# A change to a kernel

A Trainium2 kernel in Tile. Each change is traced through the code before it is run; then its result is given, and at the end why.

## The inputs

From the reference program:

~~~python
D_MODEL = 1024
BATCH = 1
SEQ = 2048
DEPTH = 1
D_MIX = D_MODEL
D_CONV = D_MIX // 2
CONV_GROUPS = 8
CONV_WIDTH = 3
D_DELTA = D_MIX - D_CONV
DN_HEADS = 4
DN_HEAD_DIM = D_DELTA // DN_HEADS
DN_CONV_WIDTH = 4
DN_CHUNK = 64
N_GROUPS = 4
EXPERTS_PER_GROUP = 8
N_EXPERTS = N_GROUPS * EXPERTS_PER_GROUP
TOP_K = 2
D_EXPERT = D_MODEL // 4
MOE_BLOCK = 128
LN_EPS = 1e-5
RMS_EPS = 1e-6
DEEP_ALPHA = (2 * DEPTH) ** 0.25
DEEP_BETA = (8 * DEPTH) ** -0.25
IN_SPLITS = [D_CONV, D_CONV, D_CONV, 3 * D_DELTA, D_DELTA, DN_HEADS, DN_HEADS]
D_IN = sum(IN_SPLITS)
kernel_name = "hymba_conv_gdn_hiermoe_deepnorm_adaln"
_drawn_inputs = setup_inputs
def setup_inputs(seed: int = 0) -> dict:
    key = jax.random.key(seed)
    ks = jax.random.split(key, 24)
    f32 = jnp.float32
    nrm = lambda k, shape, s: jax.random.normal(k, shape, f32) * s
    dt = jnp.exp(jax.random.uniform(ks[10], (DEPTH, DN_HEADS), f32, math.log(1e-3), math.log(1e-1)))
    return {
        "x": nrm(ks[0], (BATCH, SEQ, D_MODEL), 1.0),
        "c": nrm(ks[1], (BATCH, D_MODEL), 1.0),
        "w_ada": nrm(ks[2], (DEPTH, D_MODEL, 6 * D_MODEL), D_MODEL ** -0.5),
        "b_ada": nrm(ks[3], (DEPTH, 6 * D_MODEL), 0.01),
        "w_in": nrm(ks[4], (DEPTH, D_MODEL, D_IN), D_MODEL ** -0.5),
        "conv_w": nrm(ks[5], (DEPTH, CONV_WIDTH, D_CONV), CONV_WIDTH ** -0.5),
        "conv_norm_w": 1.0 + nrm(ks[6], (DEPTH, D_CONV), 0.01),
        "dn_conv_w": nrm(ks[7], (DEPTH, DN_CONV_WIDTH, 3 * D_DELTA), DN_CONV_WIDTH ** -0.5),
        "dn_A_log": jnp.log(jax.random.uniform(ks[8], (DEPTH, DN_HEADS), f32, 1.0, 16.0)),
        "dn_dt_bias": dt + jnp.log(-jnp.expm1(-dt)),
        "dn_norm_w": 1.0 + nrm(ks[9], (DEPTH, DN_HEAD_DIM), 0.01),
        "w_out": nrm(ks[11], (DEPTH, D_MIX, D_MODEL), D_MIX ** -0.5 * DEEP_BETA),
        "ln1_g": 1.0 + nrm(ks[12], (DEPTH, D_MODEL), 0.01),
        "ln1_b": nrm(ks[13], (DEPTH, D_MODEL), 0.01),
        "w_grp": nrm(ks[14], (DEPTH, D_MODEL, N_GROUPS), D_MODEL ** -0.5),
        "b_grp": nrm(ks[15], (DEPTH, N_GROUPS), 0.01),
        "w_exp": nrm(ks[16], (DEPTH, D_MODEL, N_EXPERTS), D_MODEL ** -0.5),
        "b_exp": nrm(ks[17], (DEPTH, N_EXPERTS), 0.01),
        "w_gate": nrm(ks[18], (DEPTH, N_EXPERTS, D_MODEL, D_EXPERT), D_MODEL ** -0.5),
        "w_up": nrm(ks[19], (DEPTH, N_EXPERTS, D_MODEL, D_EXPERT), D_MODEL ** -0.5),
        "w_down": nrm(ks[20], (DEPTH, N_EXPERTS, D_EXPERT, D_MODEL), D_EXPERT ** -0.5 * DEEP_BETA),
        "ln2_g": 1.0 + nrm(ks[21], (DEPTH, D_MODEL), 0.01),
        "ln2_b": nrm(ks[22], (DEPTH, D_MODEL), 0.01),
    }
def setup_inputs(seed=0):
    import zlib
    import numpy as np
    out = dict(_drawn_inputs(seed))
    spreads = {}
    factors = {'b_ada': 3.171,
     'conv_norm_w': 8.0,
     'dn_norm_w': 8.0,
     'ln1_g': 3.837,
     'ln1_b': 3.66,
     'b_grp': 33.462,
     'b_exp': 8.0,
     'ln2_g': 30.684,
     'ln2_b': 31.103}
    for name, (base, spread) in spreads.items():
        noise = np.random.default_rng([zlib.crc32(name.encode()), seed]).standard_normal(out[name].shape)
        drawn = base * np.exp(spread * noise) if base else spread * noise
        out[name] = __import__('jax').numpy.asarray(drawn.astype(out[name].dtype))
    for name, factor in factors.items():
        out[name] = (out[name] * factor).astype(out[name].dtype)
    return out
~~~

## The kernel

This version passes the check below. Parts that the changes do not touch are left out, as marked.

~~~python
from contextlib import ExitStack
import numpy as np
import concourse.bacc as bacc
import concourse.bass as bass
import concourse.tile as tile
from concourse import mybir
from concourse.bass_utils import run_bass_kernel_spmd
F32 = mybir.dt.float32
F32R = mybir.dt.float32r
I32 = mybir.dt.int32
U32 = mybir.dt.uint32
BF = mybir.dt.bfloat16
AF = mybir.ActivationFunctionType
OP = mybir.AluOpType
PSUM = bass.MemoryType.PSUM
DRAM = bass.MemoryType.DRAM
P = 128
D = 1024
SEQ = 2048
KD = D // P
# ... lines 21 to 39 left out
def dram(ap, offset, dims):
    return bass.AP(tensor=ap.tensor, offset=ap.offset + offset, ap=[list(d) for d in dims])
class Layer:
    def __init__(self, tc, ctx, I, out):
        self.tc, self.nc, self.I, self.out = tc, tc.nc, I, out
        self.ctx = ctx
        p = self.pool
        self.const = p(name="const", bufs=1)
# ... lines 48 to 64 stand in the diff
        self.mixc = p(name="mixc", bufs=1)
        self.small = p(name="small", bufs=4)
    def t16(self, shape, dt=F32, name="b16"):
        return self.big.tile(shape, dt, tag="b16", name=name)
    def t4(self, shape=(P, 1024), dt=F32, name="w4"):
        return self.wp.tile(list(shape), dt, tag="w4", name=name)
    def raw4(self, shape, name="raw"):
        return self.rawp.tile(list(shape), F32, tag="raw", name=name)
    def t2(self, shape=(P, 512), dt=F32, name="m2"):
        return self.mid.tile(list(shape), dt, tag="m2", name=name)
    def p2(self, shape=(P, 512), dt=F32, name="p2"):
        return self.pm.tile(list(shape), dt, tag="p2", name=name)
    def acc(self, name="acc"):
        return self.pacc.tile([P, 512], F32, tag="acc", name=name)
    def gps(self, name="gps"):
        return self.pgd.tile([P, 512], F32, tag="gps", name=name)
    def rsqrt(self, out, x, shape, tag="rs"):
        i = self.small.tile(list(shape), I32, tag=tag + "i", name="rsi")
        t = self.small.tile(list(shape), F32, tag=tag + "t", name="rst")
        for _ in self.newton(out, x, i, t):
            pass
    def newton(self, out, x, i, t):
# ... lines 87 to 91 left out
        for _ in range(3):
# ... lines 93 to 98 left out
    def consts(self):
        nc, c = self.nc, self.const
        mk = lambda n, s=(P, P), dt=F32: self.mixc.tile(list(s), dt, name=n)
        self.ident = c.tile([P, P], F32, name="ident")
        self.U = mk("U")
        self.ones = c.tile([P, P], F32, name="ones")
# ... lines 105 to 109 left out
        nc.vector.memset(self.ones, 1.0)
        one = self.ones
        def sel(out, in_, pattern, op, base, cm):
            g.affine_select(out, in_, pattern=pattern, compare_op=op, fill=0.0, base=base, channel_multiplier=cm)
        sel(self.ident, one, [[1, P]], OP.is_equal, 0, -1)
# ... lines 115 to 131 left out
    def columns(self, rows):
        nc = self.nc
        n = sum(k for _, _, k in rows)
        t = self.t2((P, P), name="rows_in")
        o = 0
        for ap, off, k in rows:
            self.load(t[o:o + k], dram(ap, off, [[P, k], [1, P]]))
            o += k
        ps = self.prt.tile([P, 512], F32, tag="rt", name="cols")
        nc.tensor.transpose(ps[:, 0:n], t[0:n], self.ident[0:n, 0:n])
        return ps
    def load_small(self):
        nc, I, c = self.nc, self.I, self.const
        ps = self.columns([(I["c"], 0, KD), (I["b_ada"], 0, 16)])
# ... lines 146 to 149 left out
    def load_small2(self):
        nc, I, c = self.nc, self.I, self.const
# ... lines 152 to 155 left out
        ps = self.columns([(I["dn_conv_w"], 0, 48), (I["conv_w"], 0, 12), (I["conv_norm_w"], 0, 4), (I["dn_norm_w"], 0, 1)])
# ... lines 157 to 161 left out
        self.ba_raw = self.mixc.tile([P, KD, 8], F32, name="ba_raw")
        self.load(self.ba_raw, dram(I["w_in"], 3584, [[3592, P], [P * 3592, KD], [1, 8]]))
        self.alog = c.tile([P, H], F32, name="alog")
        self.load(self.alog, dram(I["dn_A_log"], 0, [[0, P], [1, H]]))
        self.dtb = c.tile([P, H], F32, name="dtb")
        self.load(self.dtb, dram(I["dn_dt_bias"], 0, [[0, P], [1, H]]))
    def ada_load(self, p):
        w = {}
        for k in range(0, KD, 2):
            for sec in range(2):
                t = w[sec, k] = self.t2((P, 2, 256), name="ada_w")
                self.load(t, dram(self.I["w_ada"], k * P * 6144 + sec * D + p * 256, [[6144, P], [P * 6144, 2], [1, 256]]))
        return w
    def ada_part(self, p, w):
        nc, v = self.nc, self.nc.vector
        acc = self.xp.tile([P, 2, 256], F32, tag="x", name="ada_acc")
        for k in range(KD):
            sc = self.cact[:, k:k + 1]
            for sec in range(2):
                x = w[sec, k - k % 2][:, k % 2]
                if k == 0:
                    v.tensor_scalar(acc[:, sec], x, sc, None, op0=OP.mult)
                else:
                    v.scalar_tensor_tensor(acc[:, sec], x, sc, acc[:, sec], op0=OP.mult, op1=OP.add)
        ps = self.prt.tile([P, 512], F32, tag="rt", name="mod_ps")
        for j in range(4):
            nc.tensor.matmul(ps[:, j:j + 1], acc[:, j // 2, j % 2 * P:(j % 2 + 1) * P], self.ones[:, 0:1], start=True, stop=True)
# ... lines 189 to 192 left out
    def begin(self):
        nc = self.nc
        self.mod1 = self.const.tile([P, 16], F32, name="mod1")
        self.x0 = [self.t16([P, 4, D], name="x0") for _ in range(2)]
# ... lines 197 to 200 left out
        for p in range(4):
            for q in self.qs:
                if p == 0:
                    self.wq.append(self.load_w(self.wlist[q], keep=self.load))
                c = slice(p * 256, p * 256 + 256)
                self.load(self.x0[q][:, :, c], dram(self.I["x"], 4 * q * P * D + p * 256, [[D, P], [P * D, 4], [1, 256]]))
            if p == 2:
                self.load_small2()
            after = self.ada_load(p + 1) if p < 3 else None
            if p == 0:
                self.wq.append(self.load_w(self.wlist[2], keep=self.load))
                for w in self.wq:
                    for q in self.qs:
                        if len(self.begun) < BEGIN:
                            self.begun[id(w), q] = self.acc() if len(self.begun) < 3 else self.gps("acc2")
# ... lines 216 to 218 left out
            ada = after
# ... lines 220 to 226 left out
        for x in h:
            for _ in x:
                pass
        self.wq.append(self.load_w(self.wlist[3], keep=self.load))
    def product(self, ps, w, q, k):
        for n, (a, b) in enumerate(((w[0], self.hhi), (w[0], self.hlo), (w[1], self.hhi))):
            self.nc.tensor.matmul(ps, a[:, k, :], b[q][:, k, :], start=k + n == 0, stop=k == KD - 1 and n == 2)
    def ada_rest(self):
        nc, I = self.nc, self.I
        for sec in range(4):
            for n in range(2):
                c0 = 2048 + sec * D + n * 512
                acc = self.adp.tile([P, 512], F32, tag="acc", bufs=1, name="ada2_acc")
                for k in range(KD):
                    w = self.adp.tile([P, 512], F32, tag="w", name="ada2_w")
                    ld = nc.sync.dma_start(w, I["w_ada"][0, k * P:(k + 1) * P, c0:c0 + 512])
                    self.tc.keep_in_program_order(ld)
                    sc = self.cact[:, k:k + 1]
                    if k == 0:
                        nc.vector.tensor_scalar(acc, w, sc, None, op0=OP.mult)
                    else:
                        nc.vector.scalar_tensor_tensor(acc, w, sc, acc, op0=OP.mult, op1=OP.add)
                    yield
                yield
                b = self.adp.tile([1, 512], F32, tag="w", name="ada2_b")
                nc.sync.dma_start(b, dram(I["b_ada"], c0, [[1, 1], [1, 512]]))
                ps = self.gps("ada2_ps")
                nc.tensor.matmul(ps[0:1, :], self.ones[:, 0:1], acc, start=True, stop=True)
                nc.vector.tensor_tensor(b, ps[0:1, :], b, op=OP.add)
                nc.sync.dma_start(dram(self.d_mod, sec * D + n * 512, [[1, 1], [1, 512]]), b)
                yield
    def make_h(self, q):
# ... lines 259 to 263 left out
        for p in range(4):
            if first:
                x = self.x0[q][:, :, p * 256:p * 256 + 256]
            else:
                x = self.xp.tile([P, 4, 256], F32, tag="x", name="x_in")
                nc.sync.dma_start(x, dram(self.I["x"], 4 * q * P * D + p * 256, [[D, P], [P * D, 4], [1, 256]]))
            pt = []
            for d in range(2):
                ps = self.gps("xT") if first else self.acc("xT")
                for i in range(4):
                    nc.tensor.transpose(ps[:, i * P:(i + 1) * P], x[:, i, d * P:(d + 1) * P], self.ident)
                pt.append(ps)
            if first:
                yield
            for i, ps in enumerate(pt):
                d = 2 * p + i
                h = self.p2(name="hst")
# ... lines 281 to 288 left out
    def load_w(self, c0, n=P, keep=None):
        nc = self.nc
        raw = self.raw4((P, KD, n))
        (nc.sync.dma_start if keep is None else keep)(raw, dram(self.I["w_in"], c0, [[3592, P], [P * 3592, KD], [1, n]]))
        hi = self.t4((P, KD, n), F32R, name="w_hi")
        nc.scalar.activation(hi, raw, AF.Copy)
        lo = self.t4((P, KD, n), F32R, name="w_lo")
        (nc.vector if keep is None else nc.gpsimd).tensor_tensor(lo, raw, hi.bitcast(F32), op=OP.subtract)
        return hi, lo
    def next_w(self, c0):
        w = self.wq.pop(0) if self.wq else self.load_w(c0)
        assert self.wlist.pop(0) == c0
        if self.wlist and not self.wq:
            self.wq.append(self.load_w(self.wlist[0]))
        return w
    def proj(self, w, q):
        ps = self.begun.pop((id(w), q), None)
        if ps is None:
            ps = self.acc()
# ... lines 308 to 315 left out
    def beta_weights(self):
        nc, c = self.nc, self.const
        raw = self.ba_raw
        self.ba_st = self.mixc.tile([P, KD, 16], F32R, name="ba_st")
        nc.scalar.activation(self.ba_st[:, :, 0:8], raw, AF.Copy)
        nc.vector.tensor_tensor(self.ba_st[:, :, 8:16], raw, self.ba_st[:, :, 0:8].bitcast(F32), op=OP.subtract)
        self.ba_sel = c.tile([16, 8], F32, name="ba_sel")
        nc.vector.tensor_tensor(self.ba_sel, self.ident[0:16, 0:8], self.ident[0:16, 8:16], op=OP.add)
    def beta_gate(self, half):
# ... lines 325 to 327 left out
        st = self.ba_st
        pt = self.gps("ba_t")
        for q in self.qs:
            ps = self.acc()
            n = 0
            for k in range(KD):
                for b in (self.hhi, self.hlo):
                    nc.tensor.matmul(ps[:16, :], st[:, k, :], b[q][:, k, :], start=n == 0, stop=n == 2 * KD - 1)
                    n += 1
            s = self.p2(name="ba_s")
# ... lines 338 to 375 left out
    def qkv_tile(self, j):
        nc = self.nc
        w = self.next_w(1536 + j * P)
        for q in self.qs:
            ps = yield from self.proj(w, q)
            st = self.stg.tile([P, 516], F32, tag="st", name="st4")
# ... lines 382 to 404 left out
    def conv_group(self, j):
# ... lines 406 to 409 left out
        for q in self.qs:
# ... lines 411 to 414 left out
            st = self.stg.tile([P, 516], F32, tag="st", name="st3")
# ... lines 416 to 432 left out
            self.later.append(lambda y=y, cs=cs, shi=shi, slo=slo, q=q: self.conv_norm(j, q, y, cs, shi, slo))
    def conv_norm(self, j, q, y, cs, shi, slo):
        nc = self.nc
        pn = self.acc("pn")
# ... lines 437 to 445 left out
    def load_heads(self, j0, ci, name):
        t = self.t2((P, H, P), name=name)
        q, o = divmod(ci, 4)
        self.nc.sync.dma_start(t, dram(self.qkvT[q], j0 * P * QW + o * P, [[QW, P], [P * QW, H], [1, P]]))
        return t
    def gdn_consts(self):
        c = self.mixc
# ... lines 453 to 459 left out
    def gdn_a(self, ci):
# ... lines 461 to 465 left out
        for h in range(H):
            nc.tensor.transpose(pk[:, h * P:(h + 1) * P], kT[:, h], self.ident)
        for h in range(H):
            nc.tensor.transpose(pq[:, h * P:(h + 1) * P], qT[:, h], self.ident)
# ... lines 470 to 489 left out
        for h in range(H):
            nc.tensor.transpose(pv[:, h * P:(h + 1) * P], vT[:, h], self.ident)
# ... lines 492 to 496 left out
        for i, gg in enumerate((self.ghi.bitcast(F32), self.glo)):
            gu = self.t2((P, H, P), F32R, name="gu")
            nc.gpsimd.tensor_tensor(gu, self.U[:, None, :].to_broadcast([P, H, P]),
                                    gg[:, ci, :, None].to_broadcast([P, H, P]), op=OP.mult)
# ... lines 501 to 517 left out
    def heads_of(self, src, ci):
        grp, c8 = divmod(ci, 8)
        return dram(src[grp], c8 * H * P * P, [[P, P], [P * P, H], [1, P]])
    def zero_blocks(self):
# ... lines 522 to 524 left out
        for t in self.d_T:
            self.tc.keep_in_program_order(
                nc.sync.dma_start(dram(t, 0, [[4096, P], [512, 8], [1, 512]]), z[:, None, :].to_broadcast([P, 8, 512])))
    def gdn_inv(self, grp):
        nc = self.nc
        Nd = self.invp.tile([P, 32, 32], F32, tag="inv", name="Nd")
        blocks = lambda t, d: dram(t[grp], d * 32 * (P + 1), [[P * P, 32], [P, 32], [1, 32]])
        for d in range(4):
            nc.sync.dma_start(Nd[32 * d:32 * d + 32], blocks(self.d_N, d))
        T = self.invp.tile([P, 32, 32], F32, tag="inv", name="Tinv")
# ... lines 535 to 538 left out
        for i in range(31, 0, -1):
            n = 32 - i
            a = Nd[:, 0:i, i:i + 1].to_broadcast([P, i, n])
            b = T[:, i:i + 1, i:32].to_broadcast([P, i, n])
# ... lines 543 to 548 left out
        for _ in range(3):
            yield
        blk = lambda t, d: t[32 * d:32 * d + 32]
        for sd, fields in enumerate((((Nd, 2), (T, 3), (Nd, 0), (T, 2)), ((Nd, 0), (T, 1), (Nd, 1), (T, 3)))):
            for f, (t, d) in enumerate(fields):
                nc.gpsimd.dma_start(dram(self.d_op[grp], sd * 32 * 4096 + f * 32, [[128, 32], [4096, 32], [1, 32]]), blk(t, d))
# ... lines 555 to 558 left out
        self.bdn, self.bdz = (self.invp.tile([P, 2, 4, P], F32, tag="inv", name=n) for n in ("bdn", "bdz"))
        for t in (self.bdn, self.bdz):
            nc.gpsimd.memset(t, 0.0)
    def gdn_merge(self, c0):
# ... lines 563 to 567 left out
        at = lambda t, gg, row, col, n: dram(t, (g0 + gg) * P * P + row * P + col, [[P, n], [2 * P * P, 4], [1, n]])
# ... lines 569 to 571 left out
        for o, gg, pr in quarter:
            nc.sync.dma_start(op[o:o + 32], dram(self.d_op[grp], (1 - pr) * 32 * 4096 + (g0 + gg) * 128, [[4096, 32], [256, 4], [1, 128]]))
# ... lines 574 to 619 left out
    def gdn_b(self, ci):
# ... lines 621 to 679 left out
        q, off = divmod(ci, 4)
        nc.sync.dma_start(sz, dram(self.szT[q], off * P, [[QW, P], [P * QW, H], [1, P]]))
        yield
        pT = self.gps("oT")
        for h in range(H):
            nc.tensor.transpose(pT[:, h * P:(h + 1) * P], o[:, h], self.ident)
        nc.vector.scalar_tensor_tensor(fl(sz), pT, self.dnw, fl(sz), op0=OP.mult, op1=OP.mult)
        nc.sync.dma_start(dram(self.yT[q], 4 * P * QW + off * P, [[QW, P], [P * QW, H], [1, P]]), sz)
        yield
    def scratch(self):
# ... lines 690 to 695 left out
        self.d_mod = mk("d_mod", (4, D))
# ... lines 697 to 702 left out
    def row(self, t, ap, off):
        return self.nc.sync.dma_start(t, dram(ap, off, [[0, P], [1, D]]))
    def mix_setup(self):
        nc, I = self.nc, self.I
        g, v = nc.gpsimd, nc.vector
        rows = self.t16([P, 4, D], name="rows")
        lg, lb, s2, h2 = (rows[:, i] for i in range(4))
# ... lines 710 to 715 stand in the diff
            v.scalar_tensor_tensor(s2, s2, 1.0, lg, op0=OP.add, op1=OP.mult)
            g.tensor_tensor(h2, h2, t, op=OP.add)
            self.nc.scalar.activation(lg, lg, AF.Copy, scale=ALPHA)
            self.nc.scalar.activation(lb, lb, AF.Copy, scale=ALPHA)
        return fold
    def load_wout(self):
        nc, I = self.nc, self.I
        g1 = self.xp.tile([P, D], F32, tag="x", name="gate1")
        self.row(g1, self.d_mod, 0)
        self.wo = []
        for n in range(2):
# ... lines 727 to 729 left out
            for k in range(0, KD, 2):
                r = self.raw4((P, 2, 512), name="wo_raw")
                nc.sync.dma_start(r, dram(I["w_out"], k * P * D + n * 512, [[D, P], [P * D, 2], [1, 512]]))
                nc.gpsimd.tensor_tensor(r, r, g1[:, None, c].to_broadcast([P, 2, 512]), op=OP.mult)
# ... lines 734 to 736 left out
            self.wo.append((hi, lo))
            while not self.second:
                yield
    def router_consts(self):
        nc, I, c = self.nc, self.I, self.mixc
        self.wr = c.tile([P, KD, 40], F32, name="wr")
        self.br = c.tile([P, 40], F32, name="br")
        nc.vector.memset(self.wr[:, :, 4:8], 0.0)
        nc.vector.memset(self.br[:, 4:8], -3.0e38)
        for a, n, w, b in ((0, 4, "w_grp", "b_grp"), (8, 32, "w_exp", "b_exp")):
            self.tc.keep_in_program_order(nc.sync.dma_start(self.wr[:, :, a:a + n], dram(I[w], 0, [[n, P], [n * P, KD], [1, n]])))
            self.tc.keep_in_program_order(nc.sync.dma_start(self.br[:, a:a + n], dram(I[b], 0, [[0, P], [1, n]])))
# ... lines 749 to 755 left out
        nc.gpsimd.affine_select(self.Us, self.ones, pattern=[[1, P]], compare_op=OP.is_gt, fill=0.0, base=0, channel_multiplier=-1)
# ... lines 757 to 764 left out
        self.entries = []
        e = self.t2((P, 512), I32, name="none")
        nc.gpsimd.memset(e, NONE)
        nc.sync.dma_start(dram(self.d_list, 0, [[2048, P], [512, 4], [1, 512]]), e[:, None, :].to_broadcast([P, 4, 512]))
    def mix_load(self, t):
        nc = self.nc
        q, off = divmod(t, 4)
        raw = self.raw4((P, KD, P), name="y_raw")
        nc.sync.dma_start(raw, dram(self.yT[q], off * P, [[QW, P], [P * QW, KD], [1, P]]))
        x = self.xp.tile([P, D], F32, tag="x", name="x_t")
        nc.sync.dma_start(x, self.I["x"][0, t * P:(t + 1) * P, :])
        hi = self.t4((P, KD, P), F32R, name="y_hi")
        nc.scalar.activation(hi, raw, AF.Copy)
        lo = self.t4((P, KD, P), F32R, name="y_lo")
        nc.vector.tensor_tensor(lo, raw, hi.bitcast(F32), op=OP.subtract)
        self.ready[t] = hi, lo, x
    def mix_tile(self, t):
# ... lines 782 to 786 left out
        slots = ((0, 7), (1, 3)) if t % 2 else ((1, 1), (1, 5)) if 0 < t < NT - 2 else ((0, 3), (0, 7), (1, 3))
        for n in range(2):
            ps = self.acc("mix")
# ... lines 790 to 795 left out
            self.mix_sum(t, n, ps, x)
# ... lines 797 to 802 left out
        self.finish_x(t, x)
        def logits():
            self.logits(t, h)
            self.finish(t, h)
        self.later.append(logits)
        if t % 2:
            self.later += [lambda: self.route(t - 1), lambda: self.rank(t - 1)]
        if t == 0:
            self.later.insert(0, self.router_bias)
    def mix_product(self, ps, hi, lo, n, k):
        for i, (a, b) in enumerate(((hi, 0), (hi, 1), (lo, 0))):
            self.nc.tensor.matmul(ps, a[:, k, :], self.wo[n][b][:, k, :], start=k + i == 0, stop=k == KD - 1 and i == 2)
    def stats(self, t):
        sm = lambda n, w=1: self.small.tile([P, w], F32, tag="n_" + n, bufs=2, name=n)
        self.st_ = sm("st", 2), sm("nm"), sm("ssq"), sm("ve"), sm("hv"), sm("t"), self.small.tile([P, 1], I32, tag="n_i", bufs=2, name="rsi")
    def mix_sum(self, t, n, ps, x):
        xs = x[:, n * 512:(n + 1) * 512]
        self.nc.vector.scalar_tensor_tensor(xs, xs, ALPHA, ps, op0=OP.mult, op1=OP.add, accum_out=self.st_[0][:, n:n + 1])
    def center(self, t, x, lo, h, parts=1):
        nc, v = self.nc, self.nc.vector
        st, nm, ssq = self.st_[:3]
        v.tensor_scalar(nm, st[:, 0:1], st[:, 1:2], -1.0 / D, op0=OP.add, op1=OP.mult)
# ... lines 825 to 828 left out
    def ln_root(self, t):
# ... lines 830 to 838 left out
        for _ in range(3):
            v.scalar_tensor_tensor(w, rs, hv, rs, op0=OP.mult, op1=OP.mult)
            v.scalar_tensor_tensor(rs, w, 1.5, rs, op0=OP.add, op1=OP.mult)
    def finish(self, t, h):
        self.nc.vector.scalar_tensor_tensor(h, h, self.roots[:, t:t + 1], self.B2, op0=OP.mult, op1=OP.add)
        self.nc.sync.dma_start(self.d_h2[t * P:(t + 1) * P, :], h)
    def finish_x(self, t, x):
        v = self.nc.vector
        v.scalar_tensor_tensor(x, x, self.means[t], self.Ga, op0=OP.add, op1=OP.mult)
        v.scalar_tensor_tensor(x, x, self.roots[:, t:t + 1], self.Ba, op0=OP.mult, op1=OP.add)
        self.nc.sync.dma_start(self.d_xa[t * P:(t + 1) * P, :], x)
    def last_tile(self):
        nc, v, t = self.nc, self.nc.vector, NT - 1
        hi, lo, x = self.ready.pop(t)
        x0, h0 = self.last
        assert not self.later
# ... lines 855 to 884 stand in the diff
        self.route(t, 1)
        self.rank_count(t, 1)
        self.rank_sums(1)
        self.rank_place(t, 1)
# ... lines 889 to 900 stand in the diff
        o = t % 2 * 40
        self.products_sum(self.pl[:, o:o + 40], self.products_turn(h))
    def products_turn(self, h):
        nc = self.nc
        hT = []
        for n in range(2):
            ps = self.acc("hT")
            for i in range(4):
                nc.tensor.transpose(ps[:, i * P:(i + 1) * P], h[:, (4 * n + i) * P:(4 * n + i + 1) * P], self.ident)
            s = self.p2(name="hTs")
            nc.scalar.activation(s, ps, AF.Copy)
            hT.append(s)
        return hT
    def products_sum(self, out, hT):
        for k in range(KD):
            self.nc.tensor.matmul(out, hT[k // 4][:, (k % 4) * P:(k % 4 + 1) * P], self.wr[:, k, :], start=k == 0, stop=k == KD - 1)
    def route(self, t, w=2):
        nc = self.nc
        v = nc.vector
        pl = self.pl
        X = mybir.AxisListType.X
        tl = lambda n, s, dt=F32: self.small.tile([P] + list(s), dt, tag="r_" + n, bufs=2 if n in ("ent", "pi", "ge", "d", "ew") else 1, name=n)
        sm = self.rs_ = lambda n, s, dt=F32: tl(n, (2,) + tuple(s[1:]), dt)[:, 0:w]
        lg = sm("lg", (2, 40))
        for j in range(w):
            v.scalar_tensor_tensor(lg[:, j], pl[:, 40 * j:40 * j + 40], self.roots[:, t + j:t + j + 1], self.br, op0=OP.mult, op1=OP.add)
# ... lines 927 to 938 left out
        v.tensor_tensor(oh, self.iota[:, None, 0:4].to_broadcast([P, w, 4]), gi[:, :, None].to_broadcast([P, w, 4]), op=OP.is_equal)
        t84 = sm("t84", (2, 8, 4))
        for j in range(w):
            v.tensor_tensor(t84[:, j], lg[:, j, 8:40].rearrange("p (g e) -> p e g", g=4), oh[:, j, None, :].to_broadcast([P, 8, 4]), op=OP.mult)
        el = sm("el", (2, 8))
        v.tensor_reduce(el, t84, axis=X, op=OP.add)
# ... lines 945 to 954 left out
        for j in range(w):
            nc.gpsimd.tensor_copy(ent[:, j, :, 0], self.tok[:, t + j, 0:1].to_broadcast([P, 2]))
# ... lines 957 to 963 left out
    def rank(self, t):
        self.rank_count(t)
        self.rank_sums()
        self.rank_place(t)
    def rank_count(self, t, w=2):
        v, sm = self.nc.vector, self.rs_
        ge = sm("ge", (2, 2))
        v.tensor_copy(ge, self.j8[:, :, 0:2])
        v.scalar_tensor_tensor(ge, ge, float(NG), self.gi[:, :, None].to_broadcast([P, w, 2]), op0=OP.mult, op1=OP.add)
        o = sm("o", (2, 2, 32))
        for j in range(w):
            v.tensor_tensor(o[:, j], self.iota[:, None, :].to_broadcast([P, 2, 32]), ge[:, j, :, None].to_broadcast([P, 2, 32]), op=OP.is_equal)
        ob = sm("ob", (2, 32), BF)
        v.tensor_tensor(ob, o[:, :, 0], o[:, :, 1], op=OP.add)
        self.picks = ge, o, ob
    def rank_sums(self, w=2):
        pr, ob, mm = self.pl[:, 128:224], self.picks[2], self.nc.tensor.matmul
        mm(pr[:, 0:32], self.Us, ob[:, 0], start=True, stop=True)
        if w == 2:
            mm(pr[:, 32:64], self.ob, ob[:, 0], start=True, stop=False)
            mm(pr[:, 32:64], self.Us, ob[:, 1], start=False, stop=True)
        mm(pr[:, 64:96], self.ob, ob[:, 0], start=True, stop=w == 1)
        if w == 2:
            mm(pr[:, 64:96], self.ob, ob[:, 1], start=False, stop=True)
    def rank_place(self, t, w=2):
        nc, v, sm, ent, pr = self.nc, self.nc.vector, self.rs_, self.ent, self.pl[:, 128:224]
        ge, o, ob = self.picks
        rk = sm("rk", (2, 32))
        v.tensor_tensor(rk, pr[:, 0:32 * w].rearrange("p (j c) -> p j c", j=w), self.base[:, None, :].to_broadcast([P, w, 32]), op=OP.add)
        v.tensor_tensor(self.base, self.base, pr[:, 64:96], op=OP.add)
        for j in range(w):
            v.tensor_tensor(o[:, j], o[:, j], rk[:, j, None, :].to_broadcast([P, 2, 32]), op=OP.mult)
        pos = sm("pos", (2, 2))
        v.tensor_reduce(pos, o, axis=mybir.AxisListType.X, op=OP.add)
        v.scalar_tensor_tensor(pos, ge, float(SEQ), pos, op0=OP.mult, op1=OP.add)
        pi = sm("pi", (2, 2), I32)
        self.chain.append(v.tensor_copy(pi, pos))
        for j in range(w):
            for k in range(2):
                i = nc.gpsimd.indirect_dma_start(out=self.d_list, out_offset=bass.IndirectOffsetOnAxis(ap=pi[:, j, k:k + 1], axis=0),
                                                 in_=ent[:, j, k, :], in_offset=None)
                self.apart(i, self.entries)
    def apart(self, i, others):
        for j in others:
            self.tc.declare_no_dep(i.ins, j.ins, reason="places of their own")
        others.append(i)
    def after(self, i, others):
        for j in others:
# ... lines 1012 to 1022 stand in the diff
        self.pk = p(name="pk", bufs=1, space=PSUM)
    def load_up(self, e):
# ... lines 1025 to 1031 stand in the diff
    def load_first(self):
        nc, I = self.nc, self.I
        self.w_up, self.w_dn, self.raw_up, self.raw_dn = {}, {}, {}, {}
        r = self.t16([P, KD, 512], name="gu_raw0")
        for i, w in enumerate(("w_gate", "w_up")):
            nc.sync.dma_start(r[:, :, i * DE:(i + 1) * DE], dram(I[w], 0, [[DE, P], [P * DE, KD], [1, DE]]))
        self.raw_up[0] = [r[:, k:k + 2] for k in range(0, KD, 2)]
        self.raw_up[1] = []
        for k in range(KD):
            r = self.t2((P, 1, 512), name="gu_raw1")
            for i, w in enumerate(("w_gate", "w_up")):
# ... lines 1043 to 1049 stand in the diff
        nc = self.nc
        hi = self.t16([P, KD, 512], F32R, name="gu_hi")
        lo = self.t16([P, KD, 512], F32R, name="gu_lo")
        self.w_up[e] = hi, lo
        raw = self.raw_up.pop(e)
        n = KD // len(raw)
        for k, r in enumerate(raw):
# ... lines 1057 to 1068 left out
    def gather(self, idx, hr):
        return self.nc.gpsimd.indirect_dma_start(out=hr, out_offset=None, in_=self.d_h2,
                                                 in_offset=bass.IndirectOffsetOnAxis(ap=idx[:, 0:1], axis=0),
                                                 bounds_check=SEQ - 1, oob_is_err=False)
    def blank(self, t):
        self.nc.scalar.activation(t, self.ones[:, None, :].to_broadcast([P, KD, P]), AF.Copy, scale=0.0)
    def turn(self, hr):
        for k in range(KD):
            self.nc.tensor.transpose(self.pTs[k // 4][:, k % 4], hr[:, k * P:(k + 1) * P], self.ident)
# ... lines 1078 to 1095 left out
    def hidden(self, ps, idx):
        nc = self.nc
        h = self.hp.tile([P, DE], F32, tag="hid", name="hid", bufs=2)
# ... lines 1099 to 1104 left out
    def hidden_turn(self, h):
        for k in range(2):
            self.nc.tensor.transpose(self.phs[:, k], h[:, k * P:(k + 1) * P], self.ident)
    def hidden_turned(self):
        nc, ps = self.nc, self.phs
# ... lines 1110 to 1112 left out
        nc.vector.tensor_tensor(lo, ps, hi.bitcast(F32), op=OP.subtract)
# ... lines 1114 to 1129 left out
    def scatter(self, y, idx, e=None):
        i = self.nc.gpsimd.indirect_dma_start(out=self.d_xa, out_offset=bass.IndirectOffsetOnAxis(ap=idx[:, 0:1], axis=0),
                                              in_=y, in_offset=None, bounds_check=SEQ - 1, oob_is_err=False, compute_op=OP.add)
        if e is not None:
# ... lines 1134 to 1136 left out
            self.scatters.append((e, i))
    def moe(self):
# ... lines 1139 to 1145 left out
        nc.vector.tensor_reduce(sets, two, axis=mybir.AxisListType.X, op=OP.add)
# ... lines 1147 to 1164 left out
        hr = [self.hrp.tile([P, D], F32, tag="hr", name="hr") for _ in range(2)]
        for t in hr + second:
            self.blank(t)
        idx = []
        for j in range(2):
            t = mc.tile([P, NE, 4], I32, name=f"idx{j}")
            idx.append(t)
# ... lines 1172 to 1181 stand in the diff
        pd = lambda e, j: [pds[(4 * e + 2 * j + n) % 3] for n in range(2)]
        def fetch(e, j):
            rows[e, j] = r = second[e % 2] if j else hr[e] if e < 2 else self.hrp.tile([P, D], F32, tag="hr", name="hr")
# ... lines 1185 to 1191 stand in the diff
            entries(j, 6, NE, self.entries + first)
        self.after(self.row(self.gate2, self.d_mod, 3 * D), first)
        self.load_up(3)
        def turned(e, j):
            xT[e, j] = self.turned(self.pTs)
        def act(e, j):
# ... lines 1198 to 1211 left out
        for e in range(NE):
# ... lines 1213 to 1216 left out
            if e + 2 < NE:
                self.load_down(e + 2)
            if e + 4 < NE:
                self.load_up(e + 4)
# ... lines 1221 to 1224 left out
            if e < last:
                gate_up(e, 0)
                for _ in range(3):
# ... lines 1228 to 1235 left out
                for _ in su:
                    pass
# ... lines 1238 to 1249 left out
            for _ in sd:
                pass
# ... lines 1252 to 1275 left out
    def overflow_plan(self):
        nc, mc = self.nc, self.mc
        v = nc.vector
        X = mybir.AxisListType.X
# ... lines 1280 to 1292 left out
        v.tensor_tensor(mt, self.base[:, :, None].to_broadcast([P, 32, 14]),
                        thr[:, None, :].to_broadcast([P, 32, 14]), op=OP.is_gt)
        yield
        v.tensor_reduce(ov, mt, axis=X, op=OP.add)
# ... lines 1297 to 1306 left out
        for n in range(2):
            c = slice(16 * n, 16 * n + 16)
            v.tensor_tensor(me, a[:, None, :].to_broadcast([P, 16, 32]), io[:, c, None].to_broadcast([P, 16, 32]), op=OP.is_le)
            yield
            v.tensor_reduce(eb[:, c], me, axis=X, op=OP.add)
            yield
            v.tensor_tensor(me, me, ov[:, None, :].to_broadcast([P, 16, 32]), op=OP.mult)
            yield
            v.tensor_reduce(pb[:, c], me, axis=X, op=OP.add)
# ... lines 1316 to 1330 left out
    def overflow(self):
        nc, tc, mc = self.nc, self.tc, self.mc
        most = mc.tile([1, 1], F32, name="most")
        nc.vector.tensor_reduce(most, self.base[0:1, :], axis=mybir.AxisListType.X, op=OP.max)
        some = mc.tile([1, 1], I32, name="some")
        nc.vector.tensor_scalar(some, most, 2.0 * P, None, op0=OP.is_gt)
        n = nc.values_load(some[0:1, 0:1], min_val=0, max_val=1)
        with tc.For_i(0, n, 1):
            for _ in self.overflow_plan():
                pass
            self.overflow_blocks()
    def overflow_blocks(self):
        nc, tc, I, g = self.nc, self.tc, self.I, self.nc.gpsimd
        n = nc.values_load(self.nov[0:1, 0:1], min_val=0, max_val=32)
        def rows(out, src, idx):
            g.indirect_dma_start(out=out, out_offset=None, in_=src, in_offset=bass.IndirectOffsetOnAxis(ap=idx, axis=0))
        with tc.For_i(0, n, 1):
            it = self.hp.tile([P, 2, KD], I32, tag="ovi", name="ovi", bufs=1)
            g.tensor_tensor(it[:, 0], self.koff, self.plan[:, 1, 0:1].to_broadcast([P, KD]), op=OP.add)
# ... lines 1350 to 1357 stand in the diff
            for k in range(2):
                rows(raw[2][:, k], dram(I["w_down"], 0, [[D, NE * DE], [1, D]]), it[:, 1, k:k + 1])
            self.raw_up["ov"], self.raw_dn["ov"] = [r[:, k:k + 2] for r in raw[:2] for k in (0, 2)], raw[2]
            for parts in (self.split_up("ov"), self.split_down("ov")):
                for _ in parts:
                    pass
            hr = self.yp.tile([P, D], F32, tag="y", name="ov_hr")
            self.blank(hr)
            self.gather(ent, hr)
            self.gate_up(self.turned(self.turn(hr)), self.w_up["ov"], self.pgs[0])
            hT = self.hidden_T(self.hidden(self.pgs[0], ent))
            self.down(hT, self.w_dn["ov"], self.pds[0:2])
            self.scatter(self.put(self.pds[0:2]), ent)
            t = self.hp.tile([P, 3, 32], I32, tag="ovs", name="ovs", bufs=1)
# ... lines 1372 to 1378 stand in the diff
    def tail(self):
        nc = self.nc
        g, b = self.g2b2
        v, act = nc.vector, nc.scalar
        junk, stats = (self.hrp.tile([P, D], F32, tag="hr", name=n) for n in ("junk", "stats"))
# ... lines 1384 to 1387 left out
        for i in range(NT // 4):
            x = self.t16([P, 4, D], name="tail_x")
            for j in range(4):
                t = 4 * i + j
                nc.sync.dma_start(x[:, j], self.d_xa[t * P:(t + 1) * P])
                xs.append(x[:, j])
        t, cols = 0, self.pgs[0]
        for n, nv in TAIL:
            f = stats[:, 64 * len(groups):64 * len(groups) + 64]
            c = cols[:, 16 * len(groups):16 * len(groups) + 16]
            groups.append((t, n, nv, f[:, 0:24].rearrange("p (i c k) -> p i c k", i=2, c=2),
# ... lines 1399 to 1401 left out
        def sums(p):
            for t, n, nv, st, mv, sm, sq, nm, nb, rs, ve, hv, w in groups[p:p + 1]:
                for i in range(nv, n):
                    act.activation(junk, xs[t + i], AF.Identity, accum_out=sm[:, i:i + 1])
        def squares(p):
            for t, n, nv, st, mv, sm, sq, nm, nb, rs, ve, hv, w in groups[p:p + 1]:
# ... lines 1408 to 1411 left out
        def moments(p):
            for t, n, nv, st, mv, sm, sq, nm, nb, rs, ve, hv, w in groups[p:p + 1]:
                for i in range(nv):
                    for c in range(2):
                        v.bn_stats(st[:, i, c], xs[t + i][:, c * 512:c * 512 + 512])
                        yield
                    v.bn_aggr(mv[:, i], st[:, i])
                v.tensor_scalar(nm[:, 0:nv], mv[:, 0:nv, 0], -1.0, None, op0=OP.mult)
                v.tensor_scalar(ve[:, 0:nv], mv[:, 0:nv, 1], LN_EPS, None, op0=OP.add)
        def scales(p):
            for t, n, nv, st, mv, sm, sq, nm, nb, rs, ve, hv, w in groups[p:p + 1]:
# ... lines 1423 to 1441 left out
        def normal(p):
            t, n, nv, st, mv, sm, sq, nm, nb, rs, ve, hv, w_ = groups[p]
            for i in range(n):
                act.activation(xs[t + i][:, TS:], xs[t + i][:, TS:], AF.Identity, scale=rs[:, i:i + 1], bias=nb[:, i:i + 1])
        def affine(p):
            t, n, nv, st, mv, sm, sq, nm, nb, rs, ve, hv, w_ = groups[p]
            for i in range(t, t + n):
# ... lines 1449 to 1453 left out
                nc.sync.dma_start(dram(self.out, i * P * D, [[D, P], [1, D]]), x)
        def run(*works):
            for w in works:
                for _ in w:
                    pass
# ... lines 1459 to 1464 left out
        for p in range(len(groups)):
# ... lines 1466 to 1470 left out
            for big, k in ((moments(p + 2), 2), (affine(p), 1 if p + 2 < len(groups) else 2)):
                for _ in big:
                    for _ in range(k):
                        next(small, None)
            run(small)
    def main(self):
        self.begin()
        for half in range(2):
# ... lines 1479 to 1493 left out
            self.sides.append([self.gdn(half), RA if half == 0 else RB])
            for j in range(4):
                if half == 0 and j == 1:
                    self.sides.append([self.ada_rest(), ADA])
                yield from self.z_tile(j)
            for j in range(4):
                if j == 2 and half == 0:
                    self.sides.append([self.make_h(2), MH2])
                n = 0
                for _ in self.conv_group(j):
                    n += 1
                    if half == 0 and (j, n) == (3, 13):
                        self.sides.append([self.make_h(3), MH3])
                    if half == 1 and (j, n) == (3, 1):
                        self.sides.append([self.load_wout(), WO])
# ... lines 1509 to 1518 left out
        for t in range(NT):
            while self.gdn_done <= min(t + 1, NT - 1):
                self.step(self.sides[0])
            if t == NT - 4:
                self.load_first()
            if t < NT - 1:
# ... lines 1525 to 1530 stand in the diff
    def gdn(self, half):
        c0 = 8 * half
        for c in range(8):
            yield from self.gdn_a(c0 + c)
        yield from self.gdn_inv(half)
# ... lines 1536 to 1546 left out
    def drive(self):
        self.sides, self.later, self.gdn_done = [], [], 0
        for _ in self.main():
            for x in list(self.sides):
                x.append(x.pop() if len(x) > 2 else 0.0)
                x[2] += x[1]
                while x[2] >= 1 and x in self.sides:
                    x[2] -= 1
                    self.step(x)
        while self.sides:
            self.step(self.sides[0])
# ... lines 1558 to 1563 stand in the diff
            self.load_small()
            self.gdn_consts()
            self.hhi, self.hlo, self.wq, cols = {}, {}, [], []
            for j in range(4):
                cols += [1536 + (4 + j) * P, 1536 + j * P, 1536 + (8 + j) * P]
            cols += [3072 + j * P for j in range(4)]
            for j in range(4):
# ... lines 1571 to 1577 stand in the diff
                self.moe()
            with self.tc.manual_schedule(engines={mybir.EngineType.SP}):
                self.tail()
def build(tc, I, out):
    with ExitStack() as ctx:
        Layer(tc, ctx, I, out).run()
def kernel(**inputs):
    nc = bacc.Bacc("TRN2", target_bir_lowering=False, num_devices=1)
    arrays, I = {}, {}
    for name, a in inputs.items():
        a = np.ascontiguousarray(a)
        arrays[f"in_{name}_dram"] = a
        I[name] = nc.dram_tensor(f"in_{name}_dram", a.shape, mybir.dt.from_np(a.dtype), kind="ExternalInput").ap()
    out = nc.dram_tensor("out_0_dram", (1, SEQ, D), F32, kind="ExternalOutput").ap()
    with tile.TileContext(nc) as tc:
        build(tc, I, out)
    r = run_bass_kernel_spmd(nc, [arrays], core_ids=[0])
    return r.results[0]["out_0_dram"]
~~~

## The check

Each version is built for the chip and then run in the instruction-level simulator with its race detector on. The run must end, and the outputs must be finite and agree with the reference within bounds. A version can fail by a data race, a semaphore race, a deadlock, NaN or inf, wrong values, a read of memory that it has not written, or a refusal by the build. The simulator fills memory that was never written with NaN and refuses most reads of bytes that still belong to an earlier tile. Tile gives a tile its slot at its first write; tiles of one tag take their slots in the order in which the code first writes them, while other ready work may be reordered; a deadlock over slots is found when the kernel is built.

## Change 1, to the kernel above

~~~diff
--- before.py
+++ after.py
@@ -48,17 +48,19 @@
         self.dr = p(name="dr", bufs=1, space=DRAM)
         self.big = p(name="big", bufs=6)
     def pool(self, stack=None, **k):
-        return (stack or self.ctx).enter_context(self.tc.tile_pool(**k))
+        return (stack or self.ctx).enter_context(self.tc.tile_pool(reuse_waits="tile", **k))
     def mixer_pools(self, st):
         p = lambda **k: self.pool(st, **k)
         self.pacc = p(name="pacc", bufs=3, space=PSUM)
         self.pgd = p(name="pgd", bufs=4, space=PSUM)
         self.prt = p(name="prt", bufs=1, space=PSUM)
-        self.adp = p(name="adp", bufs=2)
-        self.stg = p(name="stg", bufs=2)
-        self.invp = p(name="invp", bufs=2)
+        self.early = ExitStack()
+        q = lambda **k: self.pool(self.early, side="right", **k)
+        self.adp = q(name="adp", bufs=2)
+        self.stg = q(name="stg", bufs=2)
+        self.invp = q(name="invp", bufs=2)
+        self.rawp = q(name="rawp", bufs=2)
         self.wp = p(name="wp", bufs=6)
-        self.rawp = p(name="rawp", bufs=2)
         self.xp = p(name="xp", bufs=2)
         self.mid = p(name="mid", bufs=11)
         self.pm = p(name="pm", bufs=6)
@@ -710,6 +712,9 @@
         for t, ap, off in ((lg, I["ln1_g"], 0), (lb, I["ln1_b"], 0), (s2, self.d_mod, 2 * D), (h2, self.d_mod, D)):
             self.row(t, ap, off)
         self.Ga, self.Ba, self.G2, self.B2 = lg, lb, s2, h2
+        self.b2_rows = self.mixc.tile([P, P], F32, name="b2_rows")
+        for i, (ap, off) in enumerate(((self.d_mod, D), (self.d_mod, 2 * D), (I["ln1_b"], 0))):
+            nc.sync.dma_start(self.b2_rows[KD * i:KD * i + KD], dram(ap, off, [[P, KD], [1, P]]))
         def fold():
             t = self.raw4((P, D), name="rowt")
             v.scalar_tensor_tensor(t, s2, 1.0, lb, op0=OP.add, op1=OP.mult)
@@ -855,30 +860,33 @@
         self.stats(t)
         ps = [self.acc("mix")]
         mix = lambda n, a, b: [self.mix_product(ps[n], hi, lo, n, k) for k in range(a, b)]
-        mix(0, 0, 1)
+        mix(0, 0, 4)
         turned = self.products_turn(h0)
-        mix(0, 1, 6)
+        mix(0, 4, KD)
         self.pl = self.prt.tile([P, 512], F32, tag="rt", name="lg")
         self.products_sum(self.pl[:, 0:40], turned)
-        mix(0, 6, KD)
-        self.finish(t - 1, h0)
-        self.route(t - 1, 1)
-        self.rank_count(t - 1, 1)
-        self.mix_sum(t, 0, ps[0], x)
-        ps.append(self.acc("mix"))
-        mix(1, 0, 6)
-        self.rank_sums(1)
-        mix(1, 6, KD)
         whi, wlo = self.t16([P, KD, 512], F32R, name="gu_hi"), self.t16([P, KD, 512], F32R, name="gu_lo")
         self.w_up[0] = whi, wlo
         raw = self.raw_up.pop(0)
-        for k in range(0, KD, 2):
+        def high(k):
             nc.scalar.activation(whi[:, k:k + 2], raw[k // 2], AF.Copy)
-        self.rank_place(t - 1, 1)
+        self.finish(t - 1, h0)
+        self.mix_sum(t, 0, ps[0], x)
+        self.finish_x(t - 1, x0)
+        high(0)
+        high(2)
+        self.route(t - 1, 1)
+        self.rank_count(t - 1, 1)
+        high(4)
+        high(6)
+        ps.append(self.acc("mix"))
+        mix(1, 0, KD)
+        self.rank_sums(1)
         self.mix_sum(t, 1, ps[1], x)
         h = self.t4(name="h2")
         self.center(t, x, lo, h, 2)
         turned = self.products_turn(h)
+        self.rank_place(t - 1, 1)
         self.ln_root(t)
         self.pl = self.prt.tile([P, 512], F32, tag="rt", name="lg")
         self.products_sum(self.pl[:, 0:40], turned)
@@ -889,12 +897,20 @@
         self.finish(t, h)
         for k in range(0, KD, 2):
             v.tensor_tensor(wlo[:, k:k + 2], raw[k // 2], whi[:, k:k + 2].bitcast(F32), op=OP.subtract)
-        self.finish_x(t - 1, x0)
         self.finish_x(t, x)
     def router_bias(self):
+        nc, v = self.nc, self.nc.vector
         pl = self.prt.tile([P, 512], F32, tag="rt", name="lgb")
-        self.products_sum(pl[:, 0:40], self.products_turn(self.B2))
-        self.nc.vector.tensor_tensor(self.br, self.br, pl[:, 0:40], op=OP.add)
+        nc.tensor.transpose(pl[:, 0:24], self.b2_rows[0:24], self.ident[0:24, 0:24])
+        c = self.mixc.tile([P, 64], F32, name="b2_cols")
+        v.tensor_copy(c[:, 0:24], pl[:, 0:24])
+        b2, prod = c[:, 0:KD], self.p2((P, 40, KD), name="b2_prod")
+        v.scalar_tensor_tensor(c[:, 8:16], c[:, 8:16], 1.0, c[:, 16:24], op0=OP.add, op1=OP.mult)
+        v.tensor_tensor(b2, b2, c[:, 8:16], op=OP.add)
+        v.tensor_tensor(prod, self.wr.rearrange("p k c -> p c k"), b2[:, None, :].to_broadcast([P, 40, KD]), op=OP.mult)
+        v.tensor_reduce(c[:, 24:64], prod, axis=mybir.AxisListType.X, op=OP.add)
+        nc.tensor.matmul(pl[:, 64:104], self.ones, c[:, 24:64], start=True, stop=True)
+        v.tensor_tensor(self.br, self.br, pl[:, 64:104], op=OP.add)
     def logits(self, t, h):
         if t % 2 == 0:
             self.pl = self.prt.tile([P, 512], F32, tag="rt", name="lg")
@@ -1012,11 +1028,11 @@
             self.tc.add_manual_dep(i.ins, j.ins.name, mybir.DependencyInfo(mybir.DependencyClass.Sync, mybir.DependencyReason.DATA))
     def moe_pools(self, st):
         p = lambda **k: self.pool(st, **k)
-        self.hrp = p(name="hrp", bufs=2)
-        self.rawp = p(name="raw8", bufs=6)
+        self.raws.append(p(name="raw8b", bufs=3))
         self.yp = p(name="yp", bufs=3)
         self.xtp = p(name="xtp", bufs=2)
         self.hp = p(name="hp", bufs=3)
+        self.hrp = p(name="hrp", bufs=2)
         self.mc = p(name="mc", bufs=1)
         self.small = p(name="small2", bufs=2)
         self.ph = p(name="ph", bufs=1, space=PSUM)
@@ -1025,7 +1041,7 @@
         nc, I = self.nc, self.I
         self.raw_up[e] = raw = []
         for k in range(0, KD, 4):
-            r = self.rawp.tile([P, 4, 512], F32, tag="raw", name="gu_raw")
+            r = self.raws[e % 2].tile([P, 4, 512], F32, tag="raw", name="gu_raw")
             for i, w in enumerate(("w_gate", "w_up")):
                 nc.sync.dma_start(r[:, :, i * DE:(i + 1) * DE], dram(I[w], (expert(e) * D + k * P) * DE, [[DE, P], [P * DE, 4], [1, DE]]))
             raw += [r[:, 0:2], r[:, 2:4]]
@@ -1043,7 +1059,7 @@
                 nc.sync.dma_start(r[:, 0, i * DE:(i + 1) * DE], dram(I[w], (expert(1) * D + k * P) * DE, [[DE, P], [1, DE]]))
             self.raw_up[1].append(r)
     def load_down(self, e):
-        r = self.rawp.tile([P, 2, D], F32, tag="raw", name="dn_raw")
+        r = self.raws[e % 2].tile([P, 2, D], F32, tag="raw", name="dn_raw")
         self.raw_dn[e] = r
         return self.nc.sync.dma_start(r, dram(self.I["w_down"], expert(e) * DE * D, [[D, P], [P * D, 2], [1, D]]))
     def split_up(self, e):
@@ -1172,10 +1188,11 @@
         def entries(j, a, b, deps):
             i = nc.sync.dma_start(idx[j][:, a:b], dram(self.d_list, a * SEQ * 4 + j * P * 4, [[4, P], [SEQ * 4, b - a], [1, 4]]))
             self.after(i, deps)
+        entries(0, 0, 2, self.entries)
         self.load_down(0)
-        for j in range(2):
-            entries(j, 0, 6, self.entries)
         self.load_up(2)
+        entries(0, 2, 6, self.entries)
+        entries(1, 0, 6, self.entries)
         self.load_down(1)
         at = lambda e, j: idx[j][:, e, :]
         rows, xT, hid, hT, y = {}, {}, {}, {}, {}
@@ -1185,7 +1202,7 @@
             return self.gather(at(e, j), r)
         first = [fetch(e, 0) for e in range(2)]
         for i in self.split_up(1):
-            self.after(i, self.entries[-1:])
+            pass
         for e in range(2):
             when(e, POOL, lambda: fetch(e, 1))
         for j in range(2):
@@ -1350,8 +1367,8 @@
             g.tensor_tensor(it[:, 1], self.koff, self.plan[:, 2, 0:1].to_broadcast([P, KD]), op=OP.add)
             ent = self.hp.tile([P, 4], I32, tag="ove", name="ove", bufs=1)
             rows(ent, self.d_list, self.plan[:, 0, 0:1])
-            raw = [self.rawp.tile([P, 4, 512], F32, tag="raw", name="ov_gu") for _ in range(2)]
-            raw.append(self.rawp.tile([P, 2, D], F32, tag="raw", name="ov_dn"))
+            raw = [self.raws[0].tile([P, 4, 512], F32, tag="raw", name="ov_gu") for _ in range(2)]
+            raw.append(self.raws[0].tile([P, 2, D], F32, tag="raw", name="ov_dn"))
             for k in range(KD):
                 for i, src in enumerate(("w_gate", "w_up")):
                     rows(raw[k // 4][:, k % 4, i * DE:(i + 1) * DE], dram(I[src], 0, [[DE, NE * D], [1, DE]]), it[:, 0, k:k + 1])
@@ -1372,7 +1389,7 @@
             g.tensor_copy(t, self.plan)
             g.tensor_copy(self.plan[:, :, 0:31], t[:, :, 1:32])
     def tail_rows(self):
-        gb = self.rawp.tile([P, 2, D], F32, tag="raw", name="ln2")
+        gb = self.raws[0].tile([P, 2, D], F32, tag="raw", name="ln2")
         self.g2b2 = gb[:, 0], gb[:, 1]
         for t, n in zip(self.g2b2, ("ln2_g", "ln2_b")):
             self.row(t, self.I[n], 0)
@@ -1525,6 +1542,8 @@
                 yield from self.mix_tile(t)
         while self.sides:
             self.step(self.sides[0])
+        self.early.close()
+        self.raws = [self.pool(self.late, name="raw8a", bufs=3, side="right")]
         E = mybir.EngineType
         with self.tc.manual_schedule(engines={E.PE, E.Activation, E.DVE, E.SP}):
             self.last_tile()
@@ -1558,6 +1577,7 @@
     def run(self):
         self.second, self.ready = False, {}
         self.scratch()
+        self.late = ExitStack()
         with ExitStack() as st:
             self.mixer_pools(st)
             self.consts()
@@ -1571,7 +1591,7 @@
                 cols += [512 + j * P, 1024 + j * P, j * P]
             self.wlist = cols * 2
             self.drive()
-        with ExitStack() as st:
+        with self.late as st:
             self.moe_pools(st)
             E = mybir.EngineType
             with self.tc.manual_schedule(engines={E.PE, E.Activation, E.DVE, E.Pool, E.SP}):
~~~

### Trace

1. Hunks in order.
- `pool`: every pool gets `reuse_waits="tile"`.
- `mixer_pools`: `adp`, `stg`, `invp`, `rawp` move to stack `self.early`, `side="right"`; same bufs.
- `mix_setup`: new `mixc` tile `b2_rows` [128,128], three DMAs into partitions 0:8, 8:16, 16:24.
- `last_tile`: `mix`, `high`, `finish_x`, `route`, `rank_sums`, `rank_place` reordered; tags `acc`, `rt`, `b16`, `r_*`.
- `finish_x(t - 1, x0)` leaves the end.
- `router_bias`: rewritten on `b2_rows`, `b2_cols` [128,64], `b2_prod` (tag `p2`), bank `rt`.
- `moe_pools`: `raw8` (6) becomes `raw8b` (3); `hrp` opened later.
- `load_up`, `load_down`: tiles from `self.raws[e % 2]`.
- `moe`: `entries` order; the `after` edges of `split_up(1)` removed.
- `overflow_blocks`, `tail_rows`: `self.raws[0]`.
- `main`: `early.close()`, `raw8a` (3, right) opened on `self.late`.
- `run`: `self.late` serves as the expert-phase stack.

2. Closing `early`. Is any of its tiles allocated afterwards? The close follows `while self.sides: self.step(...)`, so `gdn`, `ada_rest` and `load_wout` have ended. `raw4` is used by `mix_load` and `fold`. `last_tile` pops `self.ready.pop(t)`, filled earlier by `mix_load`, whose `hi`, `lo` are `wp` and `x` is `xp`, both still open. `raw_up[0]` is `b16`. The call of `fold` is left out; `finish` and `finish_x` of tile 0 need its result, so it precedes the close. No use of a closed pool appears.

3. Space. Per partition `early` holds `adp` 2 + 2×2 KiB, `stg` 2×2080 B, `invp` 2×4 KiB, `rawp` 2×4 KiB: 6144 + 4160 + 8192 + 8192 = 26688 B. `raw8a` needs 3×8192 = 24576 B, which fits in the freed range. The mixer grows by 512 + 256 B; `prod` is 40×8×4 = 1280 B, inside a 2048 B `p2` slot. The expert phase keeps 3 + 3 slots of 8 KiB against 6. The right side closes in stack order: `early`, then `raw8a` last with `late`. The full total cannot be formed, since `mixc` is partly left out. The verdict does not rest on what `reuse_waits` or `side` do.

4. `b2_rows`. `d_mod` row `sec` holds w_ada columns 2048 + sec·1024: row 0 is the gate (`load_wout` offset 0), row 1 the shift `h2`, row 2 the scale `s2`. `dram(ap, off, [[P, KD], [1, P]])` puts element 128k + c at partition k, column c. Partitions 0:8 get shift, 8:16 scale, 16:24 `ln1_b`. The same `d_mod` offsets D and 2D are read two lines above by `self.row`, so `ada_rest` has written them in trace order. The transpose reads `self.b2_rows[0:24]` only; partitions 24:128 stay unwritten and unread.

5. `router_bias` values. The transpose has the form of `columns`: `pl[:, 0:24]`, fp32, identity `[0:24, 0:24]`. Then `c[p, k]` = shift[128k+p], `c[p, 8+k]` = scale, `c[p, 16+k]` = ln1_b. The two Vector lines give `b2` = shift + (scale + 1)·ln1_b, which is `fold`'s `t = (s2 + 1)·lb`, `h2 = h2 + t`. `wr[p, k, c]` is row 128k + p by `[[n, P], [n * P, KD], [1, n]]`, matching `b2[p, k]`. The reduce over the last axis k yields `c[:, 24:64]`, 40 columns. `matmul(pl[:, 64:104], self.ones, c[:, 24:64])` sums partitions into all 128 rows. Columns 4:8 of `wr` are memset 0, so `br` keeps −3e38 there. `start=True` clears bits, not data, and `pl[:, 0:24]` was copied out before, since `c[:, 24:64]` depends on that copy. All operands start at partition 0, one PSUM input per Vector instruction, nothing on GpSimd. The result equals the old B2·wr.

6. `acc` slots (3) in `last_tile`. `ps[0]` is first written by `mix(0, 0, 4)`, two `hT` follow: 3 live. The Scalar copies free both. `ps[1]` is allocated after `mix_sum(t, 0, ...)`, then two `hT`. Never above 3. `mix(0,0,4)` + `mix(0,4,8)` cover k = 0..7, start at k = 0; the interleaved transposes go to other tiles, hence other banks.

7. The `rt` slot (1). The tile for t−1 is written by `products_sum`, read by `route`, written by `rank_sums(1)` at 128:160 and 192:224, read by `rank_place(t - 1, 1)`. Is `self.pl` still the old tile there? `rank_place` stands before `self.pl = self.prt.tile(...)`, so yes, and the new tile's first write follows the last reader in the order written. `rank_sums(1)` clears the bank's bits after `route` has read 0:40, because `ob` derives from it. `center` and `products_turn(h)` now lie between; they touch `st_`, `x`, `lo`, `h`, not `picks`, `ent` or `rs_`. `route(t, 1)` comes after `rank_place(t - 1, 1)`, so `r_*` tags with one slot are free in time.

8. Moved `finish_x(t - 1, x0)`. It reads `self.means[t-1]`, `roots[:, t-1]`, `Ga`, `Ba`. `finish(t - 1, h0)` two lines earlier reads the same root column, and `h0` exists only after `center`, which forms the mean. `self.stats(t)` takes new `n_*` tiles with bufs=2; `nm` of t is written later in `center`. Earlier reading only shortens the life of `x0`. `high(0,2,4,6)` write all 8 planes of `whi` before `wlo` reads them. On Scalar they precede the second `products_turn` copies, as in the old order. Can the `b16` slot for `whi` wait on something later? Old and new orders both write it within `last_tile`; the holders are `rows`, four `wo` halves if `b16` (left out), and `gu_raw0`.

9. Step 8 leaves a count open: `rows` + 4 + `gu_raw0` would be 6, leaving no slot for `whi` until a `wo` half is freed. In the old code `high` followed `mix(1, 6, KD)` in trace, but `rows` stays live to the final `finish_x`. Under that reading `wo[0]` is last read by `mix(0, 4, KD)`, which precedes `high(0)`, freeing two slots for `whi` and `wlo`. The new order still has the release before the write, with no Scalar work needed after `high(0)` to reach it.

10. Expert slots. `raws[0]`: `down(0)` 1 + `up(2)` 2 = 3. `raws[1]`: `down(1)` 1 + `up(3)` 2 = 3. Trip e = 0: `down(2)` needs `down(0)`'s slot, `up(4)` those of `up(2)`. With six shared slots the order d0, u2, u2, d1, u3, u3 filled all six. Trip 1: d3, u5 replace d1, u3. Trip 15: d17, u19 in `raws[1]`; trip 27 issues the last `load_up(31)`, trip 29 `load_down(31)`. Within each pool of three the replacement maps one to one. The split calls are left out. Overflow takes 3 tiles of `raws[0]`, all the slots; where `tail_rows` is called is left out, and that placement decides whether `ln2` competes with them.

11. `entries`. `(0,0,2)`, `(0,2,6)`, `(1,0,6)` cover the old ranges, each with `self.after(i, deps)` on the scatters. `fetch(0,0)`, `fetch(1,0)` read `idx[0][:, 0:2]`. The removed edges held `split_up(1)` behind the last list scatter; it reads `raw_up[1]` and writes `b16` tiles, never `d_list`, so data order stays tracked per tile.

12. Weighing. No printed line gives a fault. The riskiest new access is the `load_down(0)` DMA into `raw8a`, bytes just held by `early`; it is a `pool.tile` first write after `self.early.close()`, which Tile orders behind the earlier tiles' release. Residual risks, in order: a build refusal over pools or space, a slot cycle around `ln2` in `raws[0]`, a race at reuse. The forecast is a pass.

Verdict before the run: it passes the check (chance of passing: 66 in 100).

### Result

The version deadlocked.

~~~text
DeadlockException: Deadlock detected!
Tile ov_gu_17822 (needed by I-17728, BassTileLoopBlock from kernel.py::1355) is waiting for a slot of tag 'raw' of pool 'raw8a' (bufs=3); only 1 of that tag's slots is held (by ln2_17521), but this control-flow block can't start until as many are free as its body uses.
If the tiles on a line above must be live at the same time, raise bufs= for their tag or give some of them another tag.
  line 1612, in kernel: with tile.TileContext(nc) as tc:
~~~

## Trying a fix

Steps 10 and 12 named this fault: `ln2_17521` holds one of `raw8a`'s `bufs=3`, so two are free, while the loop body wants three, two `ov_gu` and one `ov_dn`. A repair supplies three slots without `ln2`: `self.raws[1]`, whose expert loads are consumed by then. `ln2` keeps its accepted place.

~~~diff
--- before.py
+++ after.py
@@ -1368,6 +1368,6 @@
             ent = self.hp.tile([P, 4], I32, tag="ove", name="ove", bufs=1)
             rows(ent, self.d_list, self.plan[:, 0, 0:1])
-            raw = [self.raws[0].tile([P, 4, 512], F32, tag="raw", name="ov_gu") for _ in range(2)]
-            raw.append(self.raws[0].tile([P, 2, D], F32, tag="raw", name="ov_dn"))
+            raw = [self.raws[1].tile([P, 4, 512], F32, tag="raw", name="ov_gu") for _ in range(2)]
+            raw.append(self.raws[1].tile([P, 2, D], F32, tag="raw", name="ov_dn"))
             for k in range(KD):
                 for i, src in enumerate(("w_gate", "w_up")):
~~~

The body asks for three 8 KiB tiles and `raw8b` has three slots, none held by `ln2`; the last odd expert's gate, up and down tiles are likely split before the overflow loop. No space total changes. What remains is a fault that the deadlock hid, such as a race at the reused bytes of the closed pools or in the reordered last tile. That risk is small beside the evidence for the slot count. Chance of passing: 87 in 100.

The patched version passed the check.

The run confirms that the overflow body fits in `raw8b` while `ln2` stays in `raw8a`; the patched version was not run on a chip. The patch cures the fault and adds no slot to either pool. It gives up no part of the change. That the odd experts' tiles are consumed by then was a guess at left-out lines. `tail_rows` is another place to mend, untested.

## Why change 1 failed

The message gives the deciding rule: a control-flow block whose tiles of a tag are all first written in its body, as here, starts only when as many slots of that tag are free as its body uses. Whatever stays live across the block counts against `bufs`, and `ln2` does, since `tail` reads it through `self.g2b2` after `self.moe()`.

Before the change the same four tiles shared `raw8` with `bufs=6`, so 1 + 3 = 4 fitted. The split into two pools of three removed that margin.

On a chip. The build stops while the instructions are being ordered, so no program exists and nothing reaches a chip.

The trace in hindsight. Step 10 reached the place and stopped: "Overflow takes 3 tiles of `raws[0]`, all the slots; where `tail_rows` is called is left out, and that placement decides whether `ln2` competes with them." Step 12 then wrote "No printed line gives a fault" and put the `ln2` cycle second among the residual risks. The placement was indeed unprinted, but the sum was not: if `ln2` was written before the overflow loop, four tiles met three slots. A separate loader, with `tail` only reading `self.g2b2`, pointed to an early load, and that deserved more than a residual risk.

The patched version passed with only the overflow tiles moved, so the run showed no second fault in the reordered last tile or in the reuse of the closed pools' bytes.

To carry over. When a pool is split or shrunk, or a long-lived tile moves into it, count for each control-flow block, such as a `tc.For_i` body, the slots of a tag that its body uses and add every other tile of that pool and tag that is live across the block; the sum must not exceed `bufs`. If the body alone takes all the slots, any long-lived tile in that pool is the first suspect.
